# Reordering a head's level, rotation and score work across three engines, and starting the first branch unit before the last deferred product

A Trainium2 kernel in raw Bass, reviewed for correctness before it was run.

## The reference

~~~python
import math
import jax, jax.numpy as jnp
from jax import lax
import numpy as np
D_MODEL = 1024
BATCH = 1
SEQ = 512
DEPTH = 1
N_META = 16
BLOCK = 128
PAD = BLOCK - N_META
CHUNK = 64
HG_HEADS = D_MODEL // 128
HG_DK = 128
HG_DV = 128
HG_KDIM = HG_HEADS * HG_DK
HG_WIDTH = HG_HEADS * HG_DV
DA_HEADS = D_MODEL // 128
DA_D = 64
DA_WIDTH = DA_HEADS * 2 * DA_D
ROPE_DIM = DA_D // 4
ROPE_THETA = 500000.0
EPS = 1e-6
PROJ_SIZES = (HG_KDIM, HG_KDIM, HG_WIDTH, HG_WIDTH,
              DA_WIDTH, DA_WIDTH, DA_WIDTH, DA_WIDTH, D_MODEL, D_MODEL)
PROJ_WIDTH = sum(PROJ_SIZES)
kernel_name = "hgrn2_diffattn_gated_hybrid"
def rmsnorm(x, g):
    xf = x.astype(jnp.float32)
    y = xf * lax.rsqrt(jnp.mean(xf * xf, axis=-1, keepdims=True) + EPS)
    return (y * g.astype(jnp.float32)).astype(x.dtype)
def split_heads(a, n_heads):
    b, l, w = a.shape
    return a.reshape(b, l, n_heads, w // n_heads).transpose(0, 2, 1, 3)
def merge_heads(a):
    b, h, l, dh = a.shape
    return a.transpose(0, 2, 1, 3).reshape(b, l, h * dh)
def rope_partial(x, pos):
    half = ROPE_DIM // 2
    inv = ROPE_THETA ** (-jnp.arange(half, dtype=jnp.float32) * 2.0 / ROPE_DIM)
    ang = pos.astype(jnp.float32)[:, None] * inv[None, :]
    cos = jnp.cos(ang).astype(x.dtype)
    sin = jnp.sin(ang).astype(x.dtype)
    x1, x2, xp = x[..., :half], x[..., half:ROPE_DIM], x[..., ROPE_DIM:]
    return jnp.concatenate([x1 * cos - x2 * sin, x2 * cos + x1 * sin, xp], axis=-1)
def hgrn2_chunked(q, logf, k, v):
    B, H, L, DK = q.shape
    DV = v.shape[-1]
    n = L // CHUNK
    def to_chunks(a):
        return a.reshape(B, H, n, CHUNK, a.shape[-1]).transpose(2, 0, 1, 3, 4)
    causal = jnp.tril(jnp.ones((CHUNK, CHUNK), dtype=bool))[None, None, :, :, None]
    def step(S, inp):
        qb, gb, kb, vb = inp
        b = jnp.cumsum(gb, axis=2)
        rel = b[:, :, :, None, :] - b[:, :, None, :, :]
        dec = jnp.where(causal, jnp.exp(jnp.minimum(rel, 0.0)), 0.0)
        A = jnp.einsum('bhtd,bhsd,bhtsd->bhts', qb, kb, dec)
        o = (jnp.einsum('bhts,bhsv->bhtv', A, vb)
             + jnp.einsum('bhtd,bhdv->bhtv', qb * jnp.exp(b), S))
        bl = b[:, :, -1:, :]
        S_new = (jnp.exp(bl[:, :, 0, :])[..., None] * S
                 + jnp.einsum('bhsd,bhsv->bhdv', kb * jnp.exp(bl - b), vb))
        return S_new, o
    S0 = jnp.zeros((B, H, DK, DV), jnp.float32)
    _, oc = lax.scan(step, S0, (to_chunks(q), to_chunks(logf), to_chunks(k), to_chunks(v)))
    return oc.transpose(1, 2, 0, 3, 4).reshape(B, H, L, DV)
def diff_attention(q1, k1, q2, k2, v, lam):
    L = q1.shape[2]
    d = q1.shape[-1]
    n = L // BLOCK
    scale = d ** -0.5
    key_idx = jnp.arange(L)
    valid_key = key_idx >= PAD
    def block(i):
        s0 = i * BLOCK
        qb1 = lax.dynamic_slice_in_dim(q1, s0, BLOCK, axis=2)
        qb2 = lax.dynamic_slice_in_dim(q2, s0, BLOCK, axis=2)
        qidx = s0 + jnp.arange(BLOCK)
        mask = valid_key[None, :] & (key_idx[None, :] <= qidx[:, None])
        def probs(qb, kk):
            s = jnp.einsum('bhqd,bhkd->bhqk', qb, kk).astype(jnp.float32) * scale
            return jax.nn.softmax(jnp.where(mask, s, -1e30), axis=-1)
        p = probs(qb1, k1) - lam * probs(qb2, k2)
        return jnp.einsum('bhqk,bhkv->bhqv', p.astype(v.dtype), v)
    out = lax.map(block, jnp.arange(n))
    B, H = q1.shape[0], q1.shape[1]
    return out.transpose(1, 2, 0, 3, 4).reshape(B, H, L, v.shape[-1])
def setup_inputs(seed: int = 0) -> dict:
    key = jax.random.key(seed)
    ks = jax.random.split(key, 14)
    f32 = jnp.float32
    nrm = lambda k, shape, s: jax.random.normal(k, shape, f32) * s
    return {
        "x": nrm(ks[0], (BATCH, SEQ, D_MODEL), 1.0),
        "meta_tokens": nrm(ks[1], (N_META, D_MODEL), 1.0),
        "norm_g": 1.0 + nrm(ks[2], (DEPTH, D_MODEL), 0.02),
        "w_in": nrm(ks[3], (DEPTH, D_MODEL, PROJ_WIDTH), D_MODEL ** -0.5),
        "hg_lb_logits": nrm(ks[4], (DEPTH + 1, HG_KDIM), 0.5),
        "hg_norm_g": 1.0 + nrm(ks[5], (DEPTH, HG_DV), 0.02),
        "da_lambda": nrm(ks[6], (DEPTH, 4, DA_D), 0.1),
        "da_norm_g": 1.0 + nrm(ks[7], (DEPTH, 2 * DA_D), 0.02),
        "w_branch_a": nrm(ks[8], (DEPTH, HG_WIDTH, D_MODEL), HG_WIDTH ** -0.5),
        "w_branch_b": nrm(ks[9], (DEPTH, DA_WIDTH, D_MODEL), DA_WIDTH ** -0.5),
        "w_out": nrm(ks[10], (DEPTH, D_MODEL, D_MODEL), D_MODEL ** -0.5),
        "final_g": 1.0 + nrm(ks[11], (D_MODEL,), 0.02),
    }
def reference(x, meta_tokens, norm_g, w_in, hg_lb_logits, hg_norm_g, da_lambda,
              da_norm_g, w_branch_a, w_branch_b, w_out, final_g):
    B, S, D = x.shape
    dt = x.dtype
    h = jnp.concatenate([jnp.zeros((B, PAD, D), dt),
                         jnp.broadcast_to(meta_tokens.astype(dt)[None], (B, N_META, D)),
                         x], axis=1)
    Lp = h.shape[1]
    idx = jnp.arange(Lp)
    valid = idx >= PAD
    pos = jnp.maximum(idx - PAD, 0)
    offs = [int(o) for o in np.cumsum(PROJ_SIZES)[:-1]]
    lb_all = jnp.cumsum(jax.nn.softmax(hg_lb_logits.astype(jnp.float32), axis=0), axis=0)
    for l in range(DEPTH):
        u = rmsnorm(h, norm_g[l])
        proj = jnp.einsum('bld,de->ble', u, w_in[l])
        hq, hf, hi, hz, aq, ak, av, az, ga, gb = jnp.split(proj, offs, axis=-1)
        lb = lb_all[l]
        f = lb + (1.0 - lb) * jax.nn.sigmoid(hf.astype(jnp.float32))
        f = jnp.where(valid[None, :, None], f, 1.0)
        kA = 1.0 - f
        oA = hgrn2_chunked(split_heads(hq.astype(jnp.float32), HG_HEADS),
                           split_heads(jnp.log(f), HG_HEADS),
                           split_heads(kA, HG_HEADS),
                           split_heads(hi.astype(jnp.float32), HG_HEADS))
        oA = merge_heads(rmsnorm(oA.astype(dt), hg_norm_g[l]))
        yA = jnp.einsum('blw,wd->bld', oA * jax.nn.silu(hz), w_branch_a[l])
        lam_init = 0.8 - 0.6 * math.exp(-0.3 * l)
        lp = da_lambda[l].astype(jnp.float32)
        lam = jnp.exp(jnp.sum(lp[0] * lp[1])) - jnp.exp(jnp.sum(lp[2] * lp[3])) + lam_init
        qh = split_heads(aq, DA_HEADS)
        kh = split_heads(ak, DA_HEADS)
        vh = split_heads(av, DA_HEADS)
        q1 = rope_partial(qh[..., :DA_D], pos)
        q2 = rope_partial(qh[..., DA_D:], pos)
        k1 = rope_partial(kh[..., :DA_D], pos)
        k2 = rope_partial(kh[..., DA_D:], pos)
        oB = diff_attention(q1, k1, q2, k2, vh, lam)
        oB = merge_heads(rmsnorm(oB, da_norm_g[l]) * (1.0 - lam_init))
        yB = jnp.einsum('blw,wd->bld', oB * jax.nn.silu(az), w_branch_b[l])
        m = jax.nn.sigmoid(ga) * yA + jax.nn.sigmoid(gb) * yB
        h = h + jnp.einsum('bld,de->ble', m, w_out[l])
    out = rmsnorm(h, final_g)
    return out[:, PAD + N_META:, :]
_drawn_inputs = setup_inputs
def setup_inputs(seed=0):
    import zlib
    import numpy as np
    out = dict(_drawn_inputs(seed))
    spreads = {}
    factors = {'norm_g': 3.44, 'hg_norm_g': 8.0, 'da_norm_g': 8.0, 'final_g': 2.827}
    for name, (base, spread) in spreads.items():
        noise = np.random.default_rng([zlib.crc32(name.encode()), seed]).standard_normal(out[name].shape)
        drawn = base * np.exp(spread * noise) if base else spread * noise
        out[name] = __import__('jax').numpy.asarray(drawn.astype(out[name].dtype))
    for name, factor in factors.items():
        out[name] = (out[name] * factor).astype(out[name].dtype)
    return out
~~~

## The kernel before

This version passed the check below.

Parts that the change does not touch are left out, as marked.

~~~python
from dataclasses import dataclass
import numpy as np
import concourse.bass as bass
from concourse import mybir
F32 = mybir.dt.float32
F32R = mybir.dt.float32r
BF16 = mybir.dt.bfloat16
U8 = mybir.dt.uint8
ALU = mybir.AluOpType
ACT = mybir.ActivationFunctionType
AX = mybir.AxisListType
P = 128
D = 1024
SEQ = 512
META = 16
TOK = META + SEQ
KT = D // P
HEADS = D // P
CH = SEQ // P
NT = CH + 1
EPS = 1e-6
LAM_INIT = 0.2
DA_D = 64
SCALE = DA_D ** -0.5
ROPE_DIM = DA_D // 4
ROPE_THETA = 500000.0
NEG = -1e30
HUGE = 3e38
LEVELS = [1 << i for i in range(7)]
SCRATCH = 4096
X_ORDER = (0, 1, CH, 2, 3)
HQ, HF, HI, HZ, AQ, AK, AV, AZ, GA, GB = (i * D for i in range(10))
UNIT = 1024
BLK = 512
SLOTS = 7
UNIT_SLOTS = 4
SLOT_OF = (0, 2, 3, 1)
SETS = 2
UNITS = 4
PARTS = 7
PAIRS = ((HI, HZ), (AV, AZ), (HF, HQ), (AK, AQ))
PAIRS_A_HEAD = len(PAIRS)
PART_ORDER = (0, 1, 4, 5, 3, 6, 2)
T_ORDER = (1, 5, 2, 4)
BY_VECTOR = (0, 1, 5, 6)
BY_DMA = (3, 2, 4)
FIRST = 2 * UNITS
UNITS_END = FIRST + 2 * UNITS
GATES = KT - 2
HEAD_PAIRS = PAIRS_A_HEAD * HEADS - 2
ALL_PAIRS = HEAD_PAIRS + GATES
B0 = UNITS_END + PARTS * ALL_PAIRS + PART_ORDER.index(4) + 1
OPENED = 2 * UNITS
LOWS_OPENED = UNITS + 1
ORDER = [(d, 0) for d in range(4)] + [(d, 1) for d in range(4)] + [(d, j) for d in range(4, KT) for j in range(2)]
BRANCH_UNITS = len(ORDER)
ALL_UNITS = BRANCH_UNITS + 8
Y_BANKS = ((1, 0, 2, 3), (4, 5, 6, 7))
OUT_BANKS = ((1, 4, 0, 5), (2, 6, 3, 7))
SLOTS_FIRST = 8 * UNITS + 4 * PARTS - 2
SLOTS_A_HEAD = 2 * PARTS * PAIRS_A_HEAD
HG_STEPS = ["l1", "l2", "l4", "l8", "l16", "l32", "l64", "keys", "values", "sums", "out", "turn"]
AT_STEPS = ["s0", "s1", "values", "t0", "s2", "a0", "t1", "a1", "t2", "s3", "a2", "t3", "a3", "turn"]
HG, AT = len(HG_STEPS), len(AT_STEPS)
FIRST_HG_AT = dict(zip(HG_STEPS, (2, 6, 10, 14, 17, 20, 23, 27, 29, 31, 35, 51)))
FIRST_AT_AT = dict(zip(AT_STEPS, (16, 16, 28, 31, 32, 34, 34, 36, 37, 40, 43, 48, 50, 57)))
HG_AT = dict(zip(HG_STEPS, (2, 7, 12, 15, 18, 22, 25, 28, 30, 33, 35, 52)))
AT_AT = dict(zip(AT_STEPS, (26, 26, 28, 33, 33, 35, 35, 37, 37, 39, 42, 46, 48, 55)))
@dataclass(frozen=True)
class Pair:
    q: object
    set: int
    loads: object
    gate: int = 0
    fours: object = 0
    adds: object = 0
def pair_of(h, p):
    q, loads = PAIRS_A_HEAD * h - 2 + p, 2 * h + 2 + p // 2
    if p % PAIRS_A_HEAD == PAIRS_A_HEAD - 1:
        return Pair(q, p % 2, loads, 0, h + 1 + p // PAIRS_A_HEAD)
    return Pair(q, p % 2, loads, 0, 0, (PAIRS_A_HEAD - 1) * h + p - 1)
def gate_pair(n):
    return Pair(HEAD_PAIRS + n, n % 2, 2 * HEADS + 2 + n // 2, n, HEADS + n + 1)
def constants():
# ... lines 85 to 87 left out
    bias[:, SEQ - P:] = np.where(k <= q, np.float32(0), np.float32(NEG))
    masks = np.zeros((P, len(LEVELS), 2, 2, P // 2), np.uint8)
    s = np.arange(P)[:, None]
    j = np.arange(P // 2)[None, :]
    for i, m in enumerate(LEVELS):
        for back in range(2):
            t = (j // m) * 2 * m + m * (1 - back) + j % m
# ... lines 95 to 105 left out
def build(nc, x, meta_tokens, norm_g, w_in, lb_logits, hg_norm_g, da_lambda, da_norm_g,
# ... lines 107 to 109 left out
    def at(name, shape, dt, offset):
        size = int(np.prod(shape[1:])) * {BF16: 2, U8: 1}.get(dt, 4)
        return nc.alloc_sbuf_tensor_at(name, shape, dt, offset=offset), offset + (size + 31) // 32 * 32
    base = SCRATCH + 128
# ... lines 114 to 119 left out
    w_sum, o = at("w_sum", [P, SETS, BLK], F32, o)
    w_hi, o = at("w_hi", [P, UNIT_SLOTS, UNIT], F32R, o)
    w_lo, o = at("w_lo", [P, UNIT_SLOTS, UNIT], F32R, o)
    region_o = o
    x_in, o2 = at("x_in", [P, NT, D], F32, region_o)
# ... lines 125 to 195 left out
    ps = nc.alloc_psum_tensor("ps", [P, 8, 512], F32)
    def bank(i):
        return ps[:, i, :]
    B_CHAIN, B_OUT, B_S, B_T, B_A = (1, 3), 3, 4, 6, 7
    PAIR = ps[:, 0:2, 0:TOK // 2]
# ... lines 201 to 268 left out
    def low_done(pr, j):
# ... lines 270 to 273 left out
        return (pair_lo[j], pr.gate) if pr.gate else (part_added[j], 16 * (pr.q + 1))
    def unit_hi(act, r, loads, slot, free, negate=False):
        act.wait_ge(w_loaded[r], 16 * loads)
        if free is not None:
            act.wait_ge(w_used, free)
        act.activation(w_hi[:, slot, :], raw_at(r), ACT.Copy).then_inc(hi_ready, 1)
        if negate:
# ... lines 281 to 284 left out
    def part_hi(act, pr, *js):
        for j in js:
# ... lines 287 to 296 left out
            else:
                act.wait_ge(w_loaded[2 * pr.set], 16 * pr.loads)
            act.wait_ge(w_used, used(pr, j) - PARTS)
            act.activation(part_at(w_hi, j), part_src(pr, j), ACT.Copy).then_inc(pair_hi[j], 1)
            if by_dma(pr, j):
# ... lines 302 to 307 left out
    def sum_2(dve, pr):
# ... lines 309 to 312 left out
        dve.tensor_tensor(a_11, w_sum[:, pr.set, :], a_11, ALU.add).then_inc(sum2_made, 1)
    def sum_4(dve, pr):
        dve.wait_ge(*low_done(pr, 3))
        dve.wait_ge(sum2_made, pr.q + 1)
# ... lines 317 to 320 left out
    HALF = SEQ // 2
# ... lines 322 to 342 left out
    with block:
# ... lines 344 to 446 left out
        def _(pool):
# ... lines 448 to 520 left out
            for r in range(SETS):
                pool.wait_ge(s3_added[r], sets_done(gate_pair(GATES - SETS + r)))
                pool.wait_ge(s1_added[r], sets_done(gate_pair(GATES - SETS + r)))
            pool.drain()
            for t in range(CH):
# ... lines 526 to 528 left out
        def _(pe):
# ... lines 530 to 563 left out
            def section(s, slot, ks):
                for k in ks:
                    w = tuple(a[:, slot, k * P:(k + 1) * P] for a in (w_hi, w_lo))
                    if s in (0, 1, 4):
                        for b in range(2):
                            last = three(recurrent_out(s, b), w, recurrent_in(s, b, k), k == 0 and (s, b) != (1, 1),
                                         k == KT - 1)
                    elif s % 2 == 0:
# ... lines 572 to 579 left out
            def unit(j, k):
# ... lines 581 to 592 left out
                section(4 + j, j, [k])
            def part(pr, j, half, meta):
                from_ = 0 if meta else META
                if half == 0:
                    pe.wait_ge(*low_done(pr, j))
                    if j == 0 and not (isinstance(pr.q, int) and pr.q == 0):
                        pe.wait_ge(c11_taken, pr.q)
                    elif j == 1 and not (isinstance(pr.q, int) and pr.q == 0):
                        pe.wait_ge(c12_out, pr.q)
                    elif j == 5:
# ... lines 603 to 609 left out
                for k in (2 * half, 2 * half + 1):
# ... lines 611 to 614 left out
                        dst = bank(2)[:, 0:HALF]
                        rhs = tuple(a[:, KT // 2 + k, META + HALF:TOK] for a in (uT_hi, uT_lo))
                    else:
                        dst = bank(2)[:, 0:HALF] if j == 1 else chain_of(pr)
                        rhs = tuple(a[:, T_ORDER.index(j), k, :] for a in (t_hi, t_lo))
                    w = tuple(part_at(a, j)[:, k * P:(k + 1) * P] for a in (w_hi, w_lo))
                    last = three(dst, w, rhs, j in (0, 1) and k == 0, k == KT // 2 - 1)
                if half == 1:
                    last.then_inc(w_used, skipped(pr, j) + 1)
            def skipped(pr, j):
                if isinstance(pr.q, int) and (pr.q, j) == (0, 1):
                    return 1
                return PART_ORDER.index(4) if isinstance(pr.q, int) and (pr.q, j) == (ALL_PAIRS - 1, 4) else 0
            def first_pairs(step):
                steps = [(pair_of(0, 2), j) for j in PART_ORDER if j != 4]
                steps += [(pair_of(0, 2) if j == 4 else pair_of(0, 3), j) for j in PART_ORDER]
                pr, j = steps[step // 2]
                if step == 0:
                    pe.wait_ge(sec_taken, UNITS + 2)
                elif step == 2:
                    pe.wait_ge(gate_ready, 4)
                if pr.q == 0 and step % 2 == 0 and j in T_ORDER:
                    pe.wait_ge(t_ready, T_ORDER.index(j) + 1)
                part(pr, j, step % 2, True)
            def half_section(s, half):
                pe.wait_ge(lo_ready, s + 1)
                pe.wait_ge(u_ready_lo, (3, NT)[half])
                for k in range(KT):
                    last = three(recurrent_out(s, half), tuple(a[:, s + 3 & 3, k * P:(k + 1) * P] for a in (w_hi, w_lo)),
                                 recurrent_in(s, half, k), k == 0, k == KT - 1)
                    if half == 1 and k % 4 == 3:
                        last.then_inc(w_used, 1)
            pe.wait_ge(ident_in, 16)
# ... lines 648 to 663 left out
            def level(h, e):
# ... lines 665 to 674 left out
                if e > 3:
                    pe.wait_ge(lvl_taken, 7 * h + e - 2)
                elif e == 3:
                    pe.wait_ge(og_ready, 2 * h + 2)
                if e == 7:
                    if isinstance(h, int) and h == 0:
                        pe.wait_ge(sec_taken, UNITS + 1)
                    else:
# ... lines 683 to 691 left out
            def keys_token_major(h):
                pe.wait_ge(lvl_ready, 7 * h + 7)
                pe.wait_ge(lvl_taken, 7 * h + 7)
                for c in range(CH - 1):
                    pe.transpose(bank(B_A)[:, c * P:(c + 1) * P],
# ... lines 697 to 727 left out
            def scores(h, b):
                if b == 0:
                    pe.wait_ge(rope_ready, h + 1)
                    pe.wait_ge(lvl_taken, 7 * h + 1)
                elif b > 1:
                    pe.wait_ge(nb_ready, 4 * h + b)
# ... lines 734 to 782 left out
            def mixers(h, t, hg_at, at_at):
# ... lines 784 to 791 left out
                if t == at_at["values"]:
                    values_ready(h, 1)
                    pe.wait_ge(lvl_taken, 7 * h + 7)
                    values_token_major(vT_b, B_T, at_done)
                if t == hg_at["values"]:
# ... lines 797 to 805 left out
                for b in range(CH):
                    if t == at_at[f"t{b}"]:
                        turn_probs(h, b)
                    if b >= 2 and t == at_at[f"s{b}"]:
                        scores(h, b)
                    if t == at_at[f"a{b}"]:
# ... lines 812 to 821 left out
            def head(h, last):
                for t in range(SLOTS_A_HEAD):
                    p, step = t // (2 * PARTS), t % (2 * PARTS)
                    j = PART_ORDER[step // 2]
                    if j != 4:
                        pr = pair_of(h, p)
                    else:
                        pr = pair_of(h, p - 1) if p > 0 else pair_of(h - 1, PAIRS_A_HEAD - 1)
                    part(pr, j, step % 2, not last or p < 2)
                    mixers(h, t, HG_AT, AT_AT)
            first_head()
            with pe.Fori(0, HEADS - 2) as i:
                head(i + 1, False)
            head(HEADS - 1, True)
            for n in range(GATES):
                if n == 0:
                    pe.wait_ge(og_ready, 2 * HEADS + 1)
                    pe.wait_ge(nb_ready, 4 * HEADS)
                for j in PART_ORDER:
                    for half in range(2):
                        if j != 4:
                            part(gate_pair(n), j, half, False)
                        elif n > 0:
                            part(gate_pair(n - 1), j, half, False)
                        else:
                            part(pair_of(HEADS - 1, PAIRS_A_HEAD - 1), j, half, False)
            for half in range(2):
                part(gate_pair(GATES - 1), 4, half, False)
            branches = (oa_hi, oa_lo), (ob_hi, ob_lo)
            pe.wait_ge(oalo_ready, 4)
            for u, (d, j) in enumerate(ORDER):
                if u == 0:
                    pe.wait_ge(c21_taken, ALL_PAIRS - 1)
                elif u == 1:
                    pe.wait_ge(c11_taken, ALL_PAIRS)
                elif u == 2:
                    pe.wait_ge(c12_out, ALL_PAIRS)
                elif u == 3:
                    pe.wait_ge(c21_taken, ALL_PAIRS)
                elif (d, j) == (0, 1):
                    pe.wait_ge(oalo_ready, 8)
                if d >= 4:
                    pe.wait_ge(y_taken, 2 * (d - 4) + j + 1)
                pe.wait_ge(lo_ready, LOWS_OPENED + u + 1)
                for k in range(KT):
                    w = tuple(a[:, SLOT_OF[u % 4], k * P:(k + 1) * P] for a in (w_hi, w_lo))
                    last = three(bank(Y_BANKS[j][d % 4]), w, tuple(a[:, k, :] for a in branches[j]), k == 0, k == KT - 1)
                last.then_inc(w_used, 2)
            pe.wait_ge(y_taken, 2 * KT - 4)
            def project(j, c, t):
                for k in range(2):
                    mt = tuple(a[:, 2 * c + k, t * P:(t + 1) * P] for a in (m_hi, m_lo))
                    ws = tuple(a[:, SLOT_OF[c], 512 * k:512 * (k + 1)] for a in (w_hi, w_lo))
                    last = three(bank(OUT_BANKS[j][t]), mt, ws, c == 0 and k == 0, c == 3 and k == 1)
                return last
            for c in range(4):
                pe.wait_ge(lo_ready, LOWS_OPENED + BRANCH_UNITS + c + 1)
                pe.wait_ge(mlo_ready, 2 * c + 2)
                for t in range(CH):
                    last = project(0, c, t)
                    if c == 3 and t < CH - 1:
                        last.then_inc(o_done, 1)
                last.then_inc(w_used, 2)
# ... lines 885 to 892 left out
        def _(act):
# ... lines 894 to 939 left out
            def first_take(s):
# ... lines 941 to 952 left out
                else:
                    act.activation(qT[:, :], bank(2), ACT.Copy).then_inc(sec_taken, 1)
            def take_first(s):
                act.wait_ge(w_used, FIRST + 2 * (s - 4) + 2)
# ... lines 957 to 1037 left out
            def values_out(h, b, v, done, step, ready):
                act.wait_ge(done, step)
                act.activation(v[:, 0:CH, :].rearrange("p c d -> p (c d)"), bank(b), ACT.Copy).then_inc(ready, 1)
            def rotated_hi(h, n):
                act.wait_ge(rotated, 2 * h + n + 1)
                act.activation((kT_hi, qT_hi)[n][:, :], (kT, qT)[n][:, :], ACT.Copy).then_inc(rothi_ready, 1)
            def c_11(h, p, last):
                pr = pair_of(h, p)
# ... lines 1046 to 1065 left out
            def c_21(h, p, last):
# ... lines 1067 to 1077 left out
                else:
                    act.activation(qT[:, 0:HALF], src, ACT.Copy).then_inc(c21_taken, 1)
            def tanh_z(h, branch):
                q = pair_of(h, branch).q
# ... lines 1082 to 1097 left out
            def first_head():
# ... lines 1099 to 1131 left out
                part_hi(act, p_3, 5)
                c_11(0, 2, False)
                part_hi(act, p_3, 3)
                norm(0, 0, B_OUT)
# ... lines 1136 to 1145 left out
                save_p50(p_3)
                c_21(0, 2, False)
                part_hi(act, p_4, 1)
                c_11(0, 3, False)
                norm(0, 1, B_A)
                part_hi(act, p_4, 3, 5, 2)
            def head(h, last):
                p_0, p_1_, p_2, p_3 = (pair_of(h, p) for p in range(PAIRS_A_HEAD))
                p_4 = pair_of(h + 1, 0)
                seed(p_0)
                part_hi(act, p_0, 6)
                part_hi(act, p_1_, 0)
                save_p1(p_0)
                part_hi(act, p_0, 4)
                rotated_hi(h, 0)
                save_p50(p_0)
                part_hi(act, p_1_, 1)
                c_21(h - 1, 3, False)
                c_11(h, 0, last)
                part_hi(act, p_1_, 3, 5, 2)
                seed(p_1_)
                part_hi(act, p_2, 0)
                save_p1(p_1_)
                part_hi(act, p_1_, 6, 4)
                c_21(h, 0, last)
                save_p50(p_1_)
                tanh_z(h, 0)
                rotated_hi(h, 1)
                part_hi(act, p_2, 1)
                c_11(h, 1, last)
                part_hi(act, p_2, 3, 2)
                keys_out(h)
                values_out(h, B_T, v_b, at_done, atn(h, "values"), vb_ready)
                seed(p_2)
                exps(h, 0)
                values_out(h, B_A, v_a, hg_done, hg(h, "values"), va_ready)
                part_hi(act, p_2, 5)
                exps(h, 1)
                c_21(h, 1, last)
                part_hi(act, p_2, 6)
# ... lines 1186 to 1199 left out
                norm(h, 0, B_OUT)
                if not last:
                    k_rest(h)
                exps(h, 3)
# ... lines 1204 to 1217 left out
                c_11(h, 3, last)
                part_hi(act, p_4, 3)
                norm(h, 1, B_A)
                part_hi(act, p_4, 2)
            first_head()
            with act.Fori(0, HEADS - 2) as i:
                head(i + 1, False)
            head(HEADS - 1, True)
            def branch_hi(u):
                raw = u % 4
                loads = gate_pair(GATES - 1).loads + 1 + u // 4
                if u < UNIT_SLOTS:
                    free = B0 if u == 3 else UNITS_END + PARTS * (ALL_PAIRS - 1) + min(2 * SLOT_OF[u] + 2, PARTS)
                else:
                    free = B0 + 2 * (u - UNIT_SLOTS) + 2
                unit_hi(act, raw, loads, SLOT_OF[raw], free)
            def split_hi(branch, e):
                hi, full = ((oa_hi, oa), (ob_hi, ob))[branch]
                act.activation(hi[:, 2 * e:2 * e + 2, :], full[:, 2 * e:2 * e + 2, :], ACT.Copy).then_inc(oahi_ready, 1)
            for n in range(GATES):
                pr = gate_pair(n)
                before = gate_pair(n - 1) if n > 0 else pair_of(HEADS - 1, 3)
                more = gate_pair(n + 1) if n + 1 < GATES else None
                seed(pr)
                part_hi(act, pr, 6)
                if more:
                    part_hi(act, more, 0)
                part_hi(act, pr, 4)
                save_p1(pr)
                if more and n > 0:
                    part_hi(act, more, 1)
                gate_21(n + 1, before)
                save_p50(pr)
                if more and n == 0:
                    part_hi(act, more, 1)
                if more:
                    part_hi(act, more, 5)
                gate_rest(n + 1, before)
                gate_11(n + 2, pr)
                if more:
                    part_hi(act, more, 3)
                    if n < 4:
                        act.wait_ge(og_ready, 2 * HEADS + 2)
                        split_hi(0, n)
                    part_hi(act, more, 2)
                else:
                    for u in range(3):
                        branch_hi(u)
            gate_21(KT - 1, gate_pair(GATES - 1))
            gate_rest(KT - 1, gate_pair(GATES - 1))
            branch_hi(3)
            for e in range(4):
                split_hi(1, e)
            def merge_hi(d):
                act.wait_ge(m_sum, d + 1)
                act.activation(m_hi[:, d, :], t_m[:, 0, :], ACT.Copy, scale=0.5).then_inc(mhi_ready, 1)
            for u, (d, j) in enumerate(ORDER):
                branch_hi(u + 4)
                if j == 1:
                    merge_hi(d)
            for u in range(BRANCH_UNITS + 4, ALL_UNITS):
                branch_hi(u)
            def square_out(j, t):
                act.wait_ge(o_taken, CH * j + t + 1)
# ... lines 1282 to 1298 left out
        def _(dve):
# ... lines 1300 to 1304 left out
            def norm_x(n):
# ... lines 1306 to 1308 left out
                if n == 0:
                    dve.wait_ge(norm_in, 16)
                    for half, ready in enumerate((x_half, x_normed)):
                        part = x_in[:, i, 512 * half:512 * (half + 1)]
                        dve.scalar_tensor_tensor(part, part, rstd[:, i:i + 1], g_in[:, 512 * half:512 * (half + 1)],
                                                 ALU.mult, ALU.mult).then_inc(ready, 1)
                    return
# ... lines 1316 to 1399 left out
            OWN = 60
# ... lines 1401 to 1467 left out
            def head(h, last):
# ... lines 1469 to 1474 left out
                def chain(ins):
                    mark(ins)
                    chained()
                def c_22(p, before=False):
                    pr = pair_of(h - 1 if before else h, p)
                    if p < 2:
# ... lines 1481 to 1486 left out
                    else:
                        dst = qT[:, HALF:]
                    if p == 3:
                        dve.wait_ge(at_done, atn(h - 1 if before else h, "s3"))
# ... lines 1491 to 1509 left out
                    c12(pr, dst)
                def gate(branch):
                    dve.wait_ge(th_ready, 2 * h + 1 + branch)
                    dve.wait_ge(og_ready, 2 * h + 1 + branch)
                    g = (gate_a, gate_b)[branch][:, :]
                    z = bank(2) if isinstance(h, int) and h == 0 else g
                    dve.scalar_tensor_tensor(g, th_z[:, :], 1.0, z, ALU.add, ALU.mult).then_inc(gate_ready, 1)
                first_products = ps[:, B_S:B_S + 2, 0:384].rearrange("p b (c t) -> p b c t", c=2)
                def next_level(m, taken=None):
                    chained()
                    if m > 1:
                        dve.wait_ge(lvl_ready, 7 * h + LEVELS.index(m))
                        if taken != 0:
                            dve.wait_ge(lvl_taken, 7 * h + LEVELS.index(m))
                    dve.wait_ge(hg_done, hg(h, f"l{m}"))
                    n = HALF // m
                    after = walk(t_of[m], 1, (n - 1, 2), (2, n // 2), (0, m))
                    ahead = walk(t_of[m], 0, (n + 1, 2), (2, n // 2), (0, m))
                    tk = t_of[m].rearrange("p (b two) -> p b two", two=2)
                    k_of, q_of = first_half(kk[:, META:], m), second_half(qq[:, :], m)
                    if m == LEVELS[-1]:
                        dve.tensor_tensor(k_of, k_of, after, ALU.mult)
                        dve.tensor_tensor(q_of, q_of, ahead, ALU.mult).then_inc(lvl_ready, 1)
                    else:
                        mark(dve.tensor_tensor(k_of, k_of, after, ALU.mult))
                        dve.tensor_tensor(q_of, q_of, ahead, ALU.mult)
                        chained()
                        dve.tensor_copy(k_mix.rearrange("p i (b two m) -> p (i b) two m", two=2, m=2 * m),
                                        walk(kk[:, META:], 0, (4 * m, HALF // (4 * m)), (HALF + 2 * m, 2), (1, 2 * m)))                             .then_inc(lvl_ready, 1)
                    if m == 1:
                        chain(dve.tensor_tensor(
                            aa[:, :, :].rearrange("p (r i) t -> p r i t", r=2), first_products[:, :, :, 0:P],
                            walk(ident[:, :], 0, (0, 2), (0, 2), (1, P)), ALU.mult))
                    mark(dve.tensor_tensor(t_of[2 * m], tk[:, :, 0], tk[:, :, 1], ALU.mult))
                def take_level(e):
                    src = bank(level_bank(e))
                    m = LEVELS[e - 1]
                    if m == 64:
                        dve.tensor_copy(v_a[0:META, CH, :], src[0:META, 256:256 + P])
                    dst = second_half(aa[:, :, :].rearrange("p c t -> p (c t)"), m)
                    mask = masks[:, e - 1, :, :]
                    got = src[:, 0:HALF].rearrange("p (r t) -> p r t", r=2)
                    if m == 1:
                        dst = dst.rearrange("p r (i b) m -> p r i (b m)", i=2)
                        mask = mask.rearrange("p r (i t) -> p r i t", i=2)
                        got = first_products[:, :, :, P:]
                    else:
                        mask, got = (t.rearrange("p r (b m) -> p r b m", m=m) for t in (mask, got))
                    dve.copy_predicated(dst, mask, got).then_inc(lvl_taken, 1)
                def step_level(e):
                    next_level(LEVELS[e - 1])
                    take_level(e)
                def norm_sum(branch):
                    if branch == 1:
# ... lines 1564 to 1572 left out
                def gated(branch):
# ... lines 1574 to 1576 left out
                    dve.scalar_tensor_tensor(out_h, bank((B_S, B_T)[branch]), (gain_a, gain_b)[branch],
                                             (gate_a, gate_b)[branch][:, :], ALU.mult, ALU.mult) \
                        .then_inc(og_ready, 1)
                def swap_pairs(t):
                    swap = [i + 8 if i < 8 else i - 8 if i < 16 else i for i in range(32)]
                    mark(dve.stream_shuffle(shuf[:, 0:t.shape[1]], t, swap))
                def turn_pairs(t, lo):
# ... lines 1584 to 1586 left out
                    mark(dve.tensor_tensor(shuf[:, 0:n], shuf[:, 0:n], rope[:, 1, lo:lo + n], ALU.mult))
                def add_pairs(t):
                    chained()
                    return dve.tensor_tensor(t, t, shuf[:, 0:t.shape[1]], ALU.add)
                def rotated_lo(n):
                    dve.wait_ge(rothi_ready, 2 * h + n + 1)
                    return dve.tensor_tensor((kT_lo, qT_lo)[n][:, :], (kT, qT)[n][:, :],
                                             (kT_hi, qT_hi)[n][:, :].bitcast(F32), ALU.subtract)
                def masked(b):
# ... lines 1596 to 1645 left out
                def first():
# ... lines 1647 to 1651 left out
                    next_level(1)
                    add_pairs(kT[:, :]).then_inc(rotated, 1)
                    take_level(1)
                    dve.wait_ge(rotated, 1)
                    swap_pairs(qT[:, :])
                    next_level(2)
                    turn_pairs(qT[:, :], META)
                    take_level(2)
                    next_level(4)
                    add_pairs(qT[:, :]).then_inc(rotated, 1)
                    rotated_lo(0)
                    take_level(3)
                    rotated_lo(1).then_inc(rope_ready, 1)
                    next_level(8)
                    gate(0)
                    take_level(4)
                    masked(0)
                    masked(1)
                    next_level(16)
                    probs(0)
                    take_level(5)
                    next_level(32)
                    part_lo(dve, p_2, 0)
                    take_level(6)
                    part_lo(dve, p_2, 1)
                    next_level(64)
                    take_level(7)
                    probs(1)
                    sum_2(dve, p_2)
                    t3_hi()
                    part_lo(dve, p_2, 5)
                    t3_add()
                    sum_4(dve, p_2)
                    t3_take()
                    gate(1)
# ... lines 1687 to 1700 left out
                    probs(3)
                    sum_4(dve, p_3)
                    part_lo(dve, p_4, 0)
                    part_lo(dve, p_3, 6)
# ... lines 1705 to 1710 left out
                    sum_2(dve, p_4)
                    next_keys()
                    gated(1)
                    part_lo(dve, p_4, 5)
                def steady():
                    c_22(3, True)
                    sum_4(dve, p_0)
                    turn_pairs(kT[:, :], 0)
                    next_level(1)
                    part_lo(dve, p_0, 6)
                    add_pairs(kT[:, :]).then_inc(rotated, 1)
                    next_level(2, 0)
                    part_lo(dve, p_1_, 0, 1)
                    take_level(1)
                    dve.wait_ge(lvl_taken, 7 * h + 1)
                    rotated_lo(0)
                    take_level(2)
                    q_given()
                    next_level(4)
                    sum_2(dve, p_1_)
                    c_12(0)
                    swap_pairs(qT[:, :])
                    c_22(0)
                    take_level(3)
                    part_lo(dve, p_1_, 5)
                    next_level(8)
                    turn_pairs(qT[:, :], META)
                    sum_4(dve, p_1_)
                    take_level(4)
                    next_level(16)
                    part_lo(dve, p_1_, 6)
                    add_pairs(qT[:, :]).then_inc(rotated, 1)
                    take_level(5)
                    next_level(32)
                    part_lo(dve, p_2, 0)
                    rotated_lo(1).then_inc(rope_ready, 1)
                    take_level(6)
                    next_level(64)
                    part_lo(dve, p_2, 1)
                    take_level(7)
                    c_12(1)
                    c_22(1)
                    masked(0)
                    masked(1)
                    sum_2(dve, p_2)
                    gate(0)
                    sum_4(dve, p_2)
                    probs(0)
                    part_lo(dve, p_2, 5)
# ... lines 1760 to 1773 left out
                    probs(3)
                    sum_4(dve, p_3)
                    part_lo(dve, p_4, 0)
                    sum_2(dve, p_4)
# ... lines 1778 to 1780 left out
                    norm_sum(1)
                    if not last:
                        opening(h + 1, mark, chain)
                    part_lo(dve, p_4, 5)
                    gated(0)
                    c_12(3)
                    if not last:
                        next_keys()
                    gated(1)
                if isinstance(h, int) and h == 0:
                    first()
                else:
                    steady()
                assert count[0] <= OWN, count
                if count[0] < OWN:
                    dve.sem_inc(dve_own, OWN - count[0])
            head(0, False)
            with dve.Fori(0, HEADS - 2) as i:
                head(i + 1, False)
            head(HEADS - 1, True)
            def branch_lo(u):
                unit_lo(dve, OPENED + u + 1, u % 4, SLOT_OF[u % 4], lo_ready)
            def split_lo(branch, e):
                lo, full, hi = ((oa_lo, oa, oa_hi), (ob_lo, ob, ob_hi))[branch]
# ... lines 1805 to 1808 left out
            for n in range(GATES):
                pr = gate_pair(n)
                before = gate_pair(n - 1) if n > 0 else pair_of(HEADS - 1, 3)
                more = gate_pair(n + 1) if n + 1 < GATES else None
                c22(before, gates_at(n + 1)[1][:, HALF:])
                if n == 0:
                    sum_4(dve, pr)
                part_lo(dve, pr, 6)
                if more:
                    part_lo(dve, more, 0)
                part_lo(dve, pr, 4)
                if 0 < n < 5:
                    split_lo(0, n - 1)
                if more:
                    sum_2(dve, more)
                    part_lo(dve, more, 1, 5)
                c12(pr, gates_at(n + 2)[0][:, HALF:])
                if more:
                    part_lo(dve, more, 3)
                    sum_4(dve, more)
                    part_lo(dve, more, 2)
            c22(gate_pair(GATES - 1), gates_at(KT - 1)[1][:, HALF:])
            for u in range(UNIT_SLOTS):
                branch_lo(u)
            for e in range(4):
                split_lo(1, e)
            def merge(d):
                if d > 0:
                    dve.wait_ge(mlo_ready, d)
                dve.wait_ge(g_tanh, d + 1)
                for b in range(2):
                    if b == 1:
                        dve.wait_ge(w_used, B0 + 2 * ORDER.index((d, 1)) + 2)
                    else:
                        dve.wait_ge(w_used, B0 + 2 * ORDER.index((d, 0)) + 2)
                    dve.scalar_tensor_tensor(t_m[:, b, :], gates_at(d)[b], 1.0, bank(Y_BANKS[b][d % 4]),
                                             ALU.add, ALU.mult).then_inc(y_taken, 1)
# ... lines 1846 to 1851 left out
            for u, (d, j) in enumerate(ORDER):
                branch_lo(u + 4)
                if j == 1:
                    merge(d)
                    merge_lo(d)
            for u in range(BRANCH_UNITS + 4, ALL_UNITS):
                branch_lo(u)
            dve.wait_ge(xres_loaded, 16 * (CH + 1))
            def add_x(j, t):
                if (j, t) == (0, CH - 1):
                    dve.wait_ge(w_used, B0 + 2 * (BRANCH_UNITS + 4))
                else:
                    dve.wait_ge(o_done, t + 1 if j == 0 else CH + t)
# ... lines 1865 to 1889 left out
_INS = ["x", "meta_tokens", "norm_g", "w_in", "hg_lb_logits", "hg_norm_g", "da_lambda", "da_norm_g",
        "w_branch_a", "w_branch_b", "w_out", "final_g"]
def kernel(**inputs):
# ... lines 1893 to 1902 left out
    for name, a in laid.items():
        arrays[f"in_{name}"] = a
        args.append(nc.dram_tensor(f"in_{name}", a.shape, mybir.dt.from_np(a.dtype), kind="ExternalInput").ap())
    args.append(nc.dram_tensor("out_0", (1, SEQ, D), F32, kind="ExternalOutput").ap())
# ... lines 1907 to 1910 left out
~~~

## The change

The change shortens stalls in the steady head and at the hand-over from the gate pairs to the branch projections. In the head, VectorE waits for its own previous level only just before the last step of `next_level`. The query rotation is respread between levels, and two PE levels run a step earlier while the first scores run a step later. At the tail, the first branch unit is split early and multiplied before part 4 of the last gate pair, and `B0`, `skipped` and the slot waits are renumbered to match.

~~~diff
--- before.py
+++ after.py
@@ -48,9 +48,9 @@
 UNITS_END = FIRST + 2 * UNITS
 GATES = KT - 2
 HEAD_PAIRS = PAIRS_A_HEAD * HEADS - 2
 ALL_PAIRS = HEAD_PAIRS + GATES
-B0 = UNITS_END + PARTS * ALL_PAIRS + PART_ORDER.index(4) + 1
+B0 = UNITS_END + PARTS * ALL_PAIRS + 1
 OPENED = 2 * UNITS
 LOWS_OPENED = UNITS + 1
 ORDER = [(d, 0) for d in range(4)] + [(d, 1) for d in range(4)] + [(d, j) for d in range(4, KT) for j in range(2)]
 BRANCH_UNITS = len(ORDER)
@@ -63,10 +63,10 @@
 AT_STEPS = ["s0", "s1", "values", "t0", "s2", "a0", "t1", "a1", "t2", "s3", "a2", "t3", "a3", "turn"]
 HG, AT = len(HG_STEPS), len(AT_STEPS)
 FIRST_HG_AT = dict(zip(HG_STEPS, (2, 6, 10, 14, 17, 20, 23, 27, 29, 31, 35, 51)))
 FIRST_AT_AT = dict(zip(AT_STEPS, (16, 16, 28, 31, 32, 34, 34, 36, 37, 40, 43, 48, 50, 57)))
-HG_AT = dict(zip(HG_STEPS, (2, 7, 12, 15, 18, 22, 25, 28, 30, 33, 35, 52)))
-AT_AT = dict(zip(AT_STEPS, (26, 26, 28, 33, 33, 35, 35, 37, 37, 39, 42, 46, 48, 55)))
+HG_AT = dict(zip(HG_STEPS, (2, 7, 11, 14, 18, 22, 25, 28, 30, 33, 35, 52)))
+AT_AT = dict(zip(AT_STEPS, (27, 27, 28, 33, 33, 35, 35, 37, 37, 39, 42, 46, 48, 55)))
 @dataclass(frozen=True)
 class Pair:
     q: object
     set: int
@@ -623,9 +623,9 @@
                     last.then_inc(w_used, skipped(pr, j) + 1)
             def skipped(pr, j):
                 if isinstance(pr.q, int) and (pr.q, j) == (0, 1):
                     return 1
-                return PART_ORDER.index(4) if isinstance(pr.q, int) and (pr.q, j) == (ALL_PAIRS - 1, 4) else 0
+                return 0
             def first_pairs(step):
                 steps = [(pair_of(0, 2), j) for j in PART_ORDER if j != 4]
                 steps += [(pair_of(0, 2) if j == 4 else pair_of(0, 3), j) for j in PART_ORDER]
                 pr, j = steps[step // 2]
@@ -844,10 +844,8 @@
                         elif n > 0:
                             part(gate_pair(n - 1), j, half, False)
                         else:
                             part(pair_of(HEADS - 1, PAIRS_A_HEAD - 1), j, half, False)
-            for half in range(2):
-                part(gate_pair(GATES - 1), 4, half, False)
             branches = (oa_hi, oa_lo), (ob_hi, ob_lo)
             pe.wait_ge(oalo_ready, 4)
             for u, (d, j) in enumerate(ORDER):
                 if u == 0:
@@ -866,8 +864,11 @@
                 for k in range(KT):
                     w = tuple(a[:, SLOT_OF[u % 4], k * P:(k + 1) * P] for a in (w_hi, w_lo))
                     last = three(bank(Y_BANKS[j][d % 4]), w, tuple(a[:, k, :] for a in branches[j]), k == 0, k == KT - 1)
                 last.then_inc(w_used, 2)
+                if u == 0:
+                    for half in range(2):
+                        part(gate_pair(GATES - 1), 4, half, False)
             pe.wait_ge(y_taken, 2 * KT - 4)
             def project(j, c, t):
                 for k in range(2):
                     mt = tuple(a[:, 2 * c + k, t * P:(t + 1) * P] for a in (m_hi, m_lo))
@@ -1168,10 +1169,10 @@
                 save_p1(p_1_)
                 part_hi(act, p_1_, 6, 4)
                 c_21(h, 0, last)
                 save_p50(p_1_)
+                rotated_hi(h, 1)
                 tanh_z(h, 0)
-                rotated_hi(h, 1)
                 part_hi(act, p_2, 1)
                 c_11(h, 1, last)
                 part_hi(act, p_2, 3, 2)
                 keys_out(h)
@@ -1226,9 +1227,9 @@
             def branch_hi(u):
                 raw = u % 4
                 loads = gate_pair(GATES - 1).loads + 1 + u // 4
                 if u < UNIT_SLOTS:
-                    free = B0 if u == 3 else UNITS_END + PARTS * (ALL_PAIRS - 1) + min(2 * SLOT_OF[u] + 2, PARTS)
+                    free = B0 + 2 if u == 3 else UNITS_END + PARTS * (ALL_PAIRS - 1) + min(2 * SLOT_OF[u] + 2, PARTS)
                 else:
                     free = B0 + 2 * (u - UNIT_SLOTS) + 2
                 unit_hi(act, raw, loads, SLOT_OF[raw], free)
             def split_hi(branch, e):
@@ -1251,8 +1252,10 @@
                 if more and n == 0:
                     part_hi(act, more, 1)
                 if more:
                     part_hi(act, more, 5)
+                if not more:
+                    branch_hi(0)
                 gate_rest(n + 1, before)
                 gate_11(n + 2, pr)
                 if more:
                     part_hi(act, more, 3)
@@ -1260,9 +1263,9 @@
                         act.wait_ge(og_ready, 2 * HEADS + 2)
                         split_hi(0, n)
                     part_hi(act, more, 2)
                 else:
-                    for u in range(3):
+                    for u in (1, 2):
                         branch_hi(u)
             gate_21(KT - 1, gate_pair(GATES - 1))
             gate_rest(KT - 1, gate_pair(GATES - 1))
             branch_hi(3)
@@ -1518,10 +1521,8 @@
                 def next_level(m, taken=None):
                     chained()
                     if m > 1:
                         dve.wait_ge(lvl_ready, 7 * h + LEVELS.index(m))
-                        if taken != 0:
-                            dve.wait_ge(lvl_taken, 7 * h + LEVELS.index(m))
                     dve.wait_ge(hg_done, hg(h, f"l{m}"))
                     n = HALF // m
                     after = walk(t_of[m], 1, (n - 1, 2), (2, n // 2), (0, m))
                     ahead = walk(t_of[m], 0, (n + 1, 2), (2, n // 2), (0, m))
@@ -1539,8 +1540,10 @@
                     if m == 1:
                         chain(dve.tensor_tensor(
                             aa[:, :, :].rearrange("p (r i) t -> p r i t", r=2), first_products[:, :, :, 0:P],
                             walk(ident[:, :], 0, (0, 2), (0, 2), (1, P)), ALU.mult))
+                    if m > 1 and taken != 0:
+                        dve.wait_ge(lvl_taken, 7 * h + LEVELS.index(m))
                     mark(dve.tensor_tensor(t_of[2 * m], tk[:, :, 0], tk[:, :, 1], ALU.mult))
                 def take_level(e):
                     src = bank(level_bank(e))
                     m = LEVELS[e - 1]
@@ -1719,30 +1722,31 @@
                     next_level(1)
                     part_lo(dve, p_0, 6)
                     add_pairs(kT[:, :]).then_inc(rotated, 1)
                     next_level(2, 0)
-                    part_lo(dve, p_1_, 0, 1)
+                    part_lo(dve, p_1_, 0)
                     take_level(1)
                     dve.wait_ge(lvl_taken, 7 * h + 1)
-                    rotated_lo(0)
+                    part_lo(dve, p_1_, 1)
                     take_level(2)
                     q_given()
                     next_level(4)
                     sum_2(dve, p_1_)
                     c_12(0)
-                    swap_pairs(qT[:, :])
+                    take_level(3)
                     c_22(0)
-                    take_level(3)
                     part_lo(dve, p_1_, 5)
                     next_level(8)
+                    swap_pairs(qT[:, :])
+                    sum_4(dve, p_1_)
                     turn_pairs(qT[:, :], META)
-                    sum_4(dve, p_1_)
                     take_level(4)
                     next_level(16)
+                    add_pairs(qT[:, :]).then_inc(rotated, 1)
                     part_lo(dve, p_1_, 6)
-                    add_pairs(qT[:, :]).then_inc(rotated, 1)
                     take_level(5)
                     next_level(32)
+                    rotated_lo(0)
                     part_lo(dve, p_2, 0)
                     rotated_lo(1).then_inc(rope_ready, 1)
                     take_level(6)
                     next_level(64)
@@ -1821,15 +1825,17 @@
                     split_lo(0, n - 1)
                 if more:
                     sum_2(dve, more)
                     part_lo(dve, more, 1, 5)
+                if not more:
+                    branch_lo(0)
                 c12(pr, gates_at(n + 2)[0][:, HALF:])
                 if more:
                     part_lo(dve, more, 3)
                     sum_4(dve, more)
                     part_lo(dve, more, 2)
             c22(gate_pair(GATES - 1), gates_at(KT - 1)[1][:, HALF:])
-            for u in range(UNIT_SLOTS):
+            for u in range(1, UNIT_SLOTS):
                 branch_lo(u)
             for e in range(4):
                 split_lo(1, e)
             def merge(d):
~~~

## The check

The check is the build for the chip, then a run in the instruction-level simulator with its race detector on. The run must end, and the outputs must be finite and agree with the reference within bounds. The ways it can end:

A. it passes
B. a data race: two accesses to the same memory (SBUF, PSUM or DRAM) that nothing orders, a PSUM bank conflict among them
C. a semaphore race: a wait that different increments can meet, or an increment or clear that is not ordered with a wait and can change what the wait sees
D. deadlock or hang: instructions wait on each other for ever, whether the build finds the cycle, the simulator stops, or the run times out
E. NaN or inf turns up in an output or on the way
F. wrong values: finite, but they differ from the reference by more than the check allows
G. a read of memory that was never written or still holds another tile's data, or an access out of bounds
H. the build refuses the kernel: no space, an operand or instruction that the hardware rules do not allow, or a check of the builder such as low-precision accumulation
I. the chip stops the program with an error

## The review, before the run

**`w_used` at the tail.** `UNITS_END` is 16 and `ALL_PAIRS` is 36. After part 2 of pair 35 the count is 16 + 252 = 268.
- Before, part (35,4) added 3, giving 271, the old `B0`.
- Now unit 0 adds 2 (270) and part (35,4) adds 1 (271). The new `B0` is 269.
- `B0 + 2*0 + 2` = 271, unit 1 gives 273 = `B0 + 4`, and the final `B0 + 2*(BRANCH_UNITS + 4)` = 309 = 268 + 32 + 1 + 8.
- A reader of part 4 that waits for 271, as before, is met by part 4 itself. PE makes all these increments in order.

**Weight slots.** Unit 0 overwrites slot 0, which holds parts 0 and 1 of pair 35. Its `free` is 16 + 245 + 2 = 263, after both. Slot 1 holds parts 4 and 5, so `branch_hi(3)` must outlast part 4, and `B0 + 2` = 271 does. Later writes to `ob_hi` and `ob_lo` follow that wait on ACT, and on VectorE through `hi_ready`.

**Banks.** Unit 0 writes bank 1, and part (35,4) continues the odd chain in bank 3. `pe.wait_ge(c21_taken, ALL_PAIRS - 1)` frees bank 1 from pair 34. The Trainium skill's PSUM page says a first matmul clears written bits only in its own bank and quadrants, so the chain in bank 3 keeps its bits. VectorE's `c22` of pair 34 precedes `branch_lo(0)`, for which PE waits through `lo_ready`.

**Tail deadlock.** `branch_hi(0)` needs parts 0 and 1 of pair 35 and the raw load. All low halves of pair 35 precede `branch_lo(0)` on VectorE, so PE reaches those parts. ACT needs nothing from `c12` of pair 35 before `branch_hi(0)`. Unit 0 does not need part (35,4). The orders of `hi_ready` and `lo_ready` are unchanged.

**`next_level` wait.** `lvl_taken` orders successive `copy_predicated` writes to `aa`. The wait still lies between `take_level(e-1)` and `take_level(e)`. The operations moved ahead of it touch `kk`, `qq` and `k_mix`, not `aa`. For `next_level(2, 0)` the explicit `dve.wait_ge(lvl_taken, 7 * h + 1)` remains. PE's bank reuse has its own wait, `7 * h + e - 2`.

**`shuf`, the doubtful place in the head.** `rotated_lo(0)` used to sit before `swap_pairs(qT)`, and its `rothi_ready` wait proved that `add_pairs(kT)` had finished reading `shuf`. The Trainium skill's VectorE page warns that the DRAIN does not make a same-engine read after write safe; the swap here is a write after a read. Two paths still close it.
- `part_lo(dve, p_1_, 1)` consumes a high half that ACT issues after `rotated_hi(h, 0)`, which waited on `rotated`.
- `chained()` in `next_level(4)` and `next_level(8)` covers marks made after that add.

`turn_pairs` and `add_pairs` each start behind a chained wait. `q_given()` still precedes the swap.

**Late `rotated_lo(0)`.** It waits on `rothi_ready`, and `kT` is rewritten only by pair 3, after the scores. `rotated_lo(1)`, later on the same engine, carries `rope_ready`, so PE sees both low halves.

**Head deadlock.** `l4` at 11 needs `next_level(2)`, which waits for step 7. `l8` at 14 needs `next_level(4)` and `take_level(2)`. `rotated_hi(h, 1)`, now ahead of `tanh_z`, waits for the add after `next_level(16)`, which needs PE step 18 and nothing later on ACT. `part_lo(dve, p_1_, 6)` still precedes PE step 24. Scores at 27 still precede `values` at 28, so the `at_done` numbering holds.

**Numerics and shapes.** The same operations run on the same operands. The mark count per head is unchanged, so `OWN` holds.

**Least trusted place.** An omitted wait using plain `B0` to mean that all parts are finished would now pass at 270, while part (35,4) may still read `t_hi` and `t_lo`. A residual-input load placed over those tensors would then race. Every visible use of `B0` is consistent.

Chances: A 79%, B 8%, C 2%, D 5%, E 1%, F 3%, G 1%, H 1%, I 0%.

Forecast: A

## The result

The version passed the check. It also gave the right result on a Trainium2 chip.

## Which parts matter

Each of these was run through the same check:

- the change without its part at lines 1255 to 1523 (from `gate_rest(n + 1, before)`) of the kernel before: passed the check
- the change without its part at lines 1543 to 1726 (from `mark(dve.tensor_tensor(t_of[2 * m], tk[:, :, 0], tk[:, :, 1], ALU.mult`) of the kernel before: failed with a data race ("RaceCondition: Single-core race (core 0) / WRITE(aa_80) without proper synchronization with prior op WRITE(aa_80) which is DVE instruction #110, but this WRITE is only synchronized with DVE instructions through #108. / Prior Instruction I-5250 : DVE CopyPredicated out=[dt.float32@aa_80_set+32:[[512, 128], [224, 2], [64, 4], [1, 32]]] in=[dt.uint8@masks_76_set+1280:[[1792, 128], [1, 256]], dt.float32@ps_set+3584:[[4096, 128], [1, 256]]]  update:S[lvl_taken]++1")
- the change without its part at lines 1732 to 1831 (from `swap_pairs(qT[:, :])`) of the kernel before: passed the check

## Why

**The level chain in `next_level`.** This is the one place where a left-out run fails. The change deletes the early wait on `lvl_taken` and puts `if m > 1 and taken != 0:` with its `dve.wait_ge(lvl_taken, 7 * h + LEVELS.index(m))` just before `mark(dve.tensor_tensor(t_of[2 * m], tk[:, :, 0], tk[:, :, 1], ALU.mult))`. What moves ahead of the wait writes `kk`, `qq` and `k_mix`. `aa` is written next by `take_level`, after the wait.

Without lines 1543 to 1726 neither wait remains, and the detector reports two unordered writes of `aa_80`. The earlier write reads masks from offset 1280, which is 5 × 256, so `e` is 6 and `m` is 32. Its source offset 3584 is 7 × 512, bank 7. The later write is not named; by code order it is `take_level(7)`.

Level 64 is the exposed one by reading. For `m` from 2 to 32 the other branch marks the `k_of` product and calls `chained()`, and that product follows `take_level(e-1)` in order, except at `next_level(2, 0)` in `steady()`, where the explicit `dve.wait_ge(lvl_taken, 7 * h + 1)` gives the order. The `m == LEVELS[-1]` branch has no such pair. The numbers fit `first()`: if `part_lo` is one instruction, #108 is the mark of `t_of[64]`, #109 is `part_lo(dve, p_2, 0)` and #110 is `take_level(6)`.

PE does not close this in the lines shown either. Its wait on `lvl_taken` for level 7 is `7 * h + e - 2`, which is the fifth take.

Keeping the early wait as well (the run without lines 1255 to 1523) also passes. The full change passes without it, so the check sees no ordering lost by deleting it.

**`shuf`.** The run without lines 1732 to 1831 puts `swap_pairs(qT[:, :])` back before `c_22(0)`, while the early `rotated_lo(0)` stays deleted. It passes. The order after `add_pairs(kT[:, :])` therefore does not rest on the wait in `rotated_lo(0)`; `part_lo(dve, p_1_, 1)` and the `chained()` calls in `next_level(2)` and `next_level(4)` that wait on marks made after that add are the likely cover.

**`rotated_lo(0)`.** In that same run, no call in the lines shown writes `kT_lo` in the steady heads. If the left-out lines hold none, those heads used an old low half, and the check still passed. In that case a pass says little about the numbers in `kT_lo`. In the full change the call sits after `next_level(32)` and before `rotated_lo(1).then_inc(rope_ready, 1)`, so it is in time for the scores.

**`w_used` at the tail.** All parts but the last give 16 + 252 = 268. Unit 0 makes 270 and part 4 of pair 35 makes 271, which is `B0 + 2`. `branch_hi(3)`, which overwrites that part's slot, waits for 271. With plain `B0`, 269, its own wait would be met at 270 (not run), but `gate_21(KT - 1, gate_pair(GATES - 1))`, ahead of it on ACT, already waits for part 4.

**Part 4 after unit 0.** On PE the order is unit 0, part 4, then the wait `pe.wait_ge(c21_taken, ALL_PAIRS)` at unit 3, so the product that this wait needs is already issued. Unit 0 itself needs `branch_lo(0)`.

The run without lines 1732 to 1831 puts `branch_lo(0)` after `c22` of pair 35 and still ends, so that `c22` does not need part 4. The run without lines 1255 to 1523 puts `branch_hi(0)` after `gate_rest` and `gate_11` and ends too. Both late together is not run.

**Not settled.** No run isolates `B0`, `skipped`, the PE move, the step tables or the order of `rotated_hi(h, 1)` and `tanh_z(h, 0)`. They are supported by the passing runs, which all contain them, by the chip run and by reading.

## On a chip

The version also gave the right result on a Trainium2 chip, so what stays open is other timing, since right values from a chip run do not prove an order. The Trainium skill's VectorE page says that the DRAIN does not make a same-engine read after write safe, measured between two consecutive Vector instructions with no semaphore. Whether the unordered writes of `aa` would go wrong on a chip rests on nothing shown.

## The review in hindsight

The forecast was right. The deciding step was "The wait still lies between `take_level(e-1)` and `take_level(e)`. The operations moved ahead of it touch `kk`, `qq` and `k_mix`, not `aa`." The run without the late wait failed on two writes of `aa` which, by code order, are such a pair.

One thing is left out: that paragraph sets `next_level(2, 0)` apart but not the last level. It does not notice that the `m == LEVELS[-1]` branch lacks the inner `mark` and `chained()`, so by reading the wait is the sole order at level 64.

The claim that `shuf` is closed without `rotated_lo(0)` is supported by the run without lines 1732 to 1831. The tail deadlock paragraph agrees with the two passing runs that move unit 0's splits later.

The least trusted place, a left-over wait on plain `B0`, did not show up as a failure. Its arithmetic was sound, and nothing in the runs tests it separately.

## What to carry to other kernels

When a wait is moved later, find the accesses it orders and check that it still stands between them, then look for the branch of the loop that has no other order; here the last level had nothing else. Two writes by one engine in program order still counted as a race when the semaphore wait between them was gone. A passing run with a part left out can also mean that the check does not see that part's numbers, so read what the reduced code computes before calling the part needless.
